# A change to a kernel

A Trainium2 kernel in Tile. Each change is traced through the code before it is run; then its result is given, and at the end why.

## The inputs

From the reference program:

~~~python
D_MODEL = 1024
BATCH = 1
SEQ = 512
DEPTH = 1
GRID_W = 64
CTX_LEN = 256
N_HEADS = 8
HEAD_DIM = 128
D_GDN = N_HEADS * HEAD_DIM
CONV_K = 5
GDN_CHUNK = 64
SGU_GROUPS = 8
SGU_GROUP_DIM = 128
D_SGU = SGU_GROUPS * SGU_GROUP_DIM
SGU_CHUNK = 128
ROWS_PER_CHUNK = SGU_CHUNK // GRID_W
N_EXPERT_GROUPS = 4
EXPERTS_PER_GROUP = 8
N_EXPERTS = N_EXPERT_GROUPS * EXPERTS_PER_GROUP
TOP_K = 2
D_EXPERT = 256
N_MOD = 6
EPS = 1e-6
COL_BETA = 3 * D_GDN
COL_A = COL_BETA + 2 * N_HEADS
COL_Z = COL_A + 2 * N_HEADS
COL_U = COL_Z + D_GDN
COL_V = COL_U + D_SGU
COL_GATE = COL_V + D_SGU
D_IN = COL_GATE + 2 * D_MODEL
kernel_name = 'hybrid_gdn_sgu_hmoe_dit_block'
~~~

The reference program's inputs, by name, type and shape:

~~~text
x: float32 [1, 512, 1024]
c: float32 [1, 1024]
ctx: float32 [1, 256, 1024]
c_ctx: float32 [1024]
ada_w: float32 [1, 1024, 6144]
ada_b: float32 [1, 6144]
norm_mix_g: float32 [1, 1024]
w_in: float32 [1, 1024, 8224]
conv_w: float32 [1, 5, 3072]
a_log: float32 [1, 2, 8]
dt_bias: float32 [1, 2, 8]
gdn_norm_g: float32 [1, 128]
sgu_ln_g: float32 [1, 1024]
sgu_ln_b: float32 [1, 1024]
sgu_w: float32 [1, 8, 128, 128]
sgu_b: float32 [1, 8, 128]
w_branch_a: float32 [1, 1024, 1024]
w_branch_b: float32 [1, 1024, 1024]
w_out: float32 [1, 1024, 1024]
norm_ffn_g: float32 [1, 1024]
router_group_w: float32 [1, 1024, 4]
router_group_b: float32 [1, 4]
router_expert_w: float32 [1, 1024, 32]
router_expert_b: float32 [1, 32]
expert_w1: float32 [1, 32, 1024, 256]
expert_w3: float32 [1, 32, 1024, 256]
expert_w2: float32 [1, 32, 256, 1024]
final_norm_g: float32 [1024]
~~~

## The kernel

This version passes the check below. Parts that the changes do not touch are left out, as marked.

~~~python
from contextlib import ExitStack
import numpy as np
import concourse.bass as bass
import concourse.tile as tile
from concourse import bass_utils, mybir
from concourse import bacc as _bacc
from concourse._compat import with_exitstack
F32 = mybir.dt.float32
F32R = mybir.dt.float32r
I32 = mybir.dt.int32
U32 = mybir.dt.uint32
AF = mybir.ActivationFunctionType
# ... lines 13 to 15 left out
MUL, ADD, SUB = ALU.mult, ALU.add, ALU.subtract
D = 1024
KT = 8
T = 512
# ... lines 20 to 23 left out
NCH = NCC + NLC
# ... lines 25 to 27 left out
def bc(ap, axis, n):
    shape = list(ap.shape)
    idx = [slice(None)] * len(shape)
    idx.insert(axis, None)
    shape.insert(axis, n)
    return ap[tuple(idx)].to_broadcast(shape)
class K:
    def __init__(self, ctx, tc, I, O):
        self.ctx, self.tc, self.nc, self.I, self.O = ctx, tc, tc.nc, I, O
        self.q = 0
        self.chain, self.cpos = [], 0
    def pool(self, name, bufs=1, space=None, es=None):
# ... lines 40 to 64 left out
        nc, I = self.nc, self.I
# ... lines 66 to 141 left out
    def rms_rows(self, xt, n, pool, pfx):
# ... lines 143 to 149 left out
        nc.scalar.activation(r, ps[:, :n], AF.Sqrt, scale=1.0 / D, bias=self.eps[:, 0:1])
# ... lines 151 to 158 left out
    def start(self):
        nc, I, c = self.nc, self.I, self.c
# ... lines 161 to 181 left out
        for k in range(2):
            s = c.tile([128, KT], F32, name=f"sc{k}")
            nc.vector.scalar_tensor_tensor(s, m[:, k, 8:16], 1.0, self.gmix, op0=ADD, op1=MUL)
            scs.append(s)
# ... lines 186 to 204 left out
    def gates(self):
# ... lines 206 to 222 left out
        nc.vector.tensor_tensor(a, pt[:, :, 0:8].rearrange("p n (d q) -> p n d q", d=2), bc(self.dtb, 1, NCH), op=ADD)
# ... lines 224 to 250 left out
        nc.vector.tensor_tensor(g.rearrange("p d n q -> p n d q"), sp, bc(na, 1, NCH), op=MUL)
# ... lines 252 to 300 left out
    def pair_front(self, q):
# ... lines 302 to 306 left out
        gr = F.tile([128, 2, NCH, 64], F32, tag="gr", name="gr")
        for k in range(2):
            for h in range(2):
                nc.sync.dma_start(gr[64 * h:64 * h + 64, k], bc(self.row_src(k, q, h, 0, NCH), 0, 64))
        for d in range(2):
            nc.gpsimd.tensor_tensor(gr[:, d], gr[:, d], bc(self.G[:, d, :, q], 2, 64), op=SUB)
        E = F.tile([128, NCH, 64], F32, tag="E", name="E")
        nc.vector.tensor_tensor(E, gr[:, 0], gr[:, 1], op=ALU.min)
        nc.scalar.activation(E, E, AF.Exp)
        for d in range(2):
            nc.gpsimd.tensor_tensor(gr[:, d], E, bc(self.nbeta[:, :, d, q], 2, 64), op=MUL)
        ss = {}
        for kind, base in (("k", 8), ("q", 0), ("v", 16)):
# ... lines 320 to 334 left out
            if kind != "v":
# ... lines 336 to 346 left out
                else:
                    nc.scalar.activation(r, ps[:, :nn], AF.Sqrt, bias=self.eps[:, 0:1])
                    nc.vector.reciprocal(r, r)
                    ktok, L, X = self.k_side(P, kT, r, gr)
# ... lines 351 to 358 left out
        nc.gpsimd.tensor_tensor(S[:, 1], S[:, 0], bc(self.mdn, 1, NLC), op=MUL)
        nc.gpsimd.tensor_tensor(S[:, 0], S[:, 0], bc(self.mup, 1, NLC), op=MUL)
# ... lines 361 to 367 left out
    def k_side(self, P, kT, rk, gr):
        nc, F = self.nc, self.fp
        ktok = P.tile([128, NCH, 128], F32, tag="ktok", name="ktok")
        for g in range(0, NCH, 4):
# ... lines 372 to 374 left out
            nc.vector.tensor_tensor(ktok[:, g:g + 4], pt, bc(rk[:, g:g + 4], 2, 128), op=MUL)
# ... lines 376 to 381 left out
        for n0, nn in ((0, 8), (8, 4)):
# ... lines 383 to 389 left out
            for d in range(2):
                nc.vector.tensor_tensor(L[:, n0:n0 + nn, d], pk[:, :nn], gr[:, d, n0:n0 + nn], op=MUL)
        X = self.subst(L)
        return ktok, L, X
    def subst(self, L):
# ... lines 395 to 410 left out
        for j in range(1, 31):
# ... lines 412 to 414 left out
            nc.vector.tensor_tensor(tv, bc(X[:, j + 1:, j], 2, j), bc(X[:, j, :j], 1, m), op=MUL)
# ... lines 416 to 458 left out
    def scan_step(self, c, step, d):
# ... lines 460 to 472 left out
        else:
            if not last:
                dec = P.tile([128, 2, 128], F32, tag=f"dec{d}", name="dec")
                nc.gpsimd.tensor_tensor(dec, st, bc(self.gl[:, :, d, n, q], 2, 128), op=MUL)
# ... lines 477 to 479 left out
            hops.append(i.ins)
# ... lines 481 to 486 left out
        hops.append(i.ins)
        ns = None
        if not last:
# ... lines 490 to 493 left out
            hops.append(nc.tensor.matmul(pu, c["ktok"][:, n, :], vd, start=True, stop=True).ins)
# ... lines 495 to 524 left out
    def pair_out(self, c):
# ... lines 526 to 537 left out
        nc.gpsimd.tensor_tensor(o, o, bc(r, 2, 128), op=MUL)
# ... lines 539 to 572 left out
    def sgu(self, bp, mp):
        nc, I = self.nc, self.I
# ... lines 575 to 580 left out
        nc.scalar.dma_start(t2, bc(I["bs"], 0, 128))
# ... lines 582 to 610 left out
        for g in range(8):
# ... lines 612 to 617 left out
            nc.vector.scalar_tensor_tensor(t.rearrange("p (n q) -> p n q", n=4), pm, lng[:, g:g + 1],
                                           bc(t2[:, g, :], 1, 4), op0=MUL, op1=ADD)
# ... lines 620 to 640 left out
    def col_row(self, name, col, pool, rpool=None):
# ... lines 642 to 648 left out
        row = (rpool or pool).tile([128, D], F32, name=name)
        nc.sync.dma_start(row, bc(d.rearrange("k p -> (k p)"), 0, 128))
        return row
    def load_wo(self, pool):
        nc = self.nc
        self.wo = []
        for kt in range(KT):
            raw = self.wp.tile([128, D], F32, tag="raw", bufs=3, name="woraw")
            nc.sync.dma_start(raw, self.I["wo"][128 * kt:128 * kt + 128])
            wh = pool.tile([128, D], F32R, name=f"woh{kt}")
            wl = pool.tile([128, D], F32R, name=f"wol{kt}")
            self.split(wh, wl, raw, nc.gpsimd if kt % 3 == 0 else nc.vector)
            self.wo.append((wh, wl))
    def tail_rows(self, pool):
        nc, I = self.nc, self.I
# ... lines 664 to 673 left out
        nc.scalar.dma_start(br, bc(I["br"], 0, 128))
        w3 = pool.tile([128, KT, 36], F32, name="w3")
        nc.gpsimd.tensor_tensor(w3, wr, bc(self.mods[1][:, 0, 8:16], 2, 36), op=MUL)
        nc.gpsimd.tensor_tensor(wr, wr, bc(sc, 2, 36), op=MUL)
# ... lines 678 to 682 left out
    def tail_mix(self, R3):
        nc, I, c = self.nc, self.I, self.c
# ... lines 685 to 690 left out
        h2d = self.dp.tile([T, D], F32, name="h2d")
        for n in range(4):
            x1 = op.tile([128, D], F32, tag="x1", bufs=2, name="x1")
# ... lines 694 to 716 left out
            h2 = op.tile([128, D], F32, tag="h2", bufs=self.H2, name="h2")
            ss = op.tile([128, 2], F32, tag="ss2", bufs=2, name="ss2")
            nc.scalar.activation(h2, x1, AF.Square, accum_out=ss[:, 0:1])
            nc.scalar.activation(ss[:, 1:2], ss[:, 0:1], AF.Sqrt, scale=1.0 / D, bias=self.eps[:, 0:1])
# ... lines 721 to 725 left out
            nc.scalar.dma_start(self.x1d[128 * n:128 * n + 128], x1)
# ... lines 727 to 731 left out
        self.xs = self.pool("xs")
        self.eh = self.pool("eh")
        self.xst = self.xs.tile([128, KT, 2 * T + 128], F32, name="xst")
        nc.gpsimd.memset(self.xst[:, :, 2 * T:], 0.0)
        self.route(lg)
    def first_max(self, p, w, tag, out=None):
# ... lines 738 to 742 left out
        nc.vector.tensor_tensor(eq, p, bc(mx, 2, n), op=ALU.is_equal)
        nc.vector.tensor_tensor(eq, eq, bc(w, 1, 4), op=MUL)
# ... lines 745 to 748 left out
    def route(self, lg):
# ... lines 750 to 764 left out
        row = rp.tile([128, 128], F32, name="row")
        iot(row, [[1, 128]])
        gl, le = lg[:, :, 0:4], lg[:, :, 4:36].rearrange("p n (g e) -> p n g e", g=4)
        gm, gi, geq = self.first_max(gl, w8[:, 4:8], "g")
        nc.vector.tensor_tensor(geq, geq, bc(gi, 2, 4), op=ALU.is_equal)
        t4 = rp.tile([128, 4, 4, 8], F32, name="t4")
        nc.vector.tensor_tensor(t4, le, bc(geq, 3, 8), op=MUL)
# ... lines 772 to 775 left out
        nc.vector.tensor_tensor(eq, eq, bc(i1, 2, 8), op=ALU.is_equal)
        nc.vector.scalar_tensor_tensor(li, eq, -3.0e38, li, op0=MUL, op1=ADD)
        l2, _, _ = self.first_max(li, w8, "b", ei[:, 1])
        nc.vector.scalar_tensor_tensor(ei, bc(gi, 1, 2), 8.0, ei, op0=MUL, op1=ADD)
        e8 = ei.rearrange("p k n -> p (k n)")
        OH = rp.tile([128, 8, 32], BF, name="OH")
        nc.vector.tensor_tensor(OH, bc(we, 1, 8), bc(e8, 2, 32), op=ALU.is_equal)
        LT = rp.tile([128, 8, 32], BF, name="LT")
        nc.vector.tensor_tensor(LT, bc(e8, 2, 32), bc(we, 1, 8), op=ALU.is_gt)
# ... lines 785 to 790 left out
        slot = rp.tile([128, 2, 4, 32], F32, name="slot")
        nc.vector.tensor_tensor(slot, OH.rearrange("p (k n) e -> p k n e", k=2), bc(pr, 1, 2), op=MUL)
        pos = rp.tile([128, 2, 4], F32, name="pos")
        nc.vector.tensor_reduce(pos, slot, axis=X, op=ADD)
# ... lines 795 to 804 left out
        nc.vector.tensor_tensor(ge, bc(p8, 2, 9), bc(thr, 1, 8), op=ALU.is_ge)
# ... lines 806 to 809 left out
        for i in range(0, 8, 4):
            nc.vector.tensor_tensor(ohr[:, i:i + 4], bc(row, 1, 4), bc(r8[:, i:i + 4], 2, 128), op=ALU.is_equal)
# ... lines 812 to 814 left out
        for o in range(2):
            nc.gpsimd.tensor_tensor(jt[:, o], ohj, bc(self.tokn[:, o], 2, 8), op=MUL)
# ... lines 817 to 829 left out
        for i, t in enumerate((de, ce)):
            nc.gpsimd.tensor_tensor(slot.rearrange("p k n e -> p (k n) e"), OH, bc(t, 1, 8), op=MUL)
# ... lines 832 to 841 left out
        nc.vector.tensor_tensor(eg, gl, bc(gm, 2, 4), op=SUB)
# ... lines 843 to 851 left out
        for j in range(8):
            xg = rp.tile([128, D], F32, tag="xg", bufs=self.XG, name="xg")
# ... lines 854 to 858 left out
            nc.scalar.copy(self.xst[:, 0:4, 128 * j:128 * j + 128], pt[:, 0:4])
            nc.vector.tensor_copy(self.xst[:, 4:8, 128 * j:128 * j + 128], pt[:, 4:8])
# ... lines 861 to 864 left out
    def moe_setup(self):
# ... lines 866 to 882 left out
        self.ysort = self.dp.tile([32 * CAP + 2 * T, D], F32, name="ysort")
    def zeros(self, pool):
# ... lines 885 to 891 left out
        z = bc(z, 1, 8)
        return [lambda e=e: nc.sync.dma_start(v[e:e + g, a:], z) for e in range(0, 32, g)] + \
            [lambda e=e: nc.sync.dma_start(w[e], z) for e in range(2 * T // 128)]
    def eraw_tile(self, name):
        return self.er.tile([128, 2048], F32, tag="eraw", bufs=self.ER, name=name)
    def expert_load(self, e):
        nc = self.nc
        for k in range(3):
            if (e, k) in self.eraw or (e, k) in self.parts:
                continue
            r = self.eraw_tile("eraw")
            nc.sync.dma_start(r, self.I["we"][e, k])
            self.eraw[e, k] = r
    def expert_split(self, e):
        nc = self.nc
        for k in range(3):
# ... lines 908 to 911 left out
            for h in range(2):
# ... lines 913 to 920 left out
                self.parts[e, k].append((hi, lo))
    def expert(self, e):
        nc, ew = self.nc, self.ew
# ... lines 924 to 933 left out
        xw = self.xst[:, :, win]
# ... lines 935 to 939 left out
        hid = ew.tile([128, 256], F32, tag="hid", bufs=2, name="hid")
# ... lines 941 to 944 left out
            nc.tensor.transpose(pt[:, j, :], hid[:, 128 * j:128 * j + 128], self.ident)
        hh = ew.tile([128, 2, 128], F32R, tag="hh", bufs=2, name="hh")
        hl = ew.tile([128, 2, 128], F32R, tag="hl", bufs=2, name="hl")
        nc.scalar.copy(hh, pt)
        nc.vector.tensor_tensor(hl, pt, hh.bitcast(F32), op=SUB)
        p2 = self.psm.tile([128, 2, 512], F32, tag="p2", bufs=2, name="p2")
        for h in range(2):
            w2 = lambda i: (lambda kt: parts[2][kt][i][:, 512 * h:512 * h + 512])
            self.mm3(p2[:, h, :], lambda kt: hh[:, kt, :], lambda kt: hl[:, kt, :], w2(0), w2(1), kts=2)
        y = ew.tile([128, D], F32, tag="ey", bufs=self.EY, name="ey")
        nc.vector.tensor_tensor(y, p2.rearrange("p a b -> p (a b)"), self.m5, op=MUL)
        n = nc.values_load(self.cnti[0:1, e:e + 1], engines=(ET.SP,), min_val=0, max_val=T,
                           skip_runtime_bounds_check_because="an expert has at most T tokens")
        for a, b in self.PIECES:
            kw = dict(cond=n > a) if a else {}
            nc.sync.dma_start(self.ysort[CAP * e + a:CAP * e + b], y[a:b], **kw)
    def overflow(self):
        nc, tc, ew = self.nc, self.tc, self.ew
        mx = ew.tile([1, 1], I32, name="mx")
        nc.vector.tensor_reduce(mx, self.count[0:1, :], axis=mybir.AxisListType.X, op=ALU.max)
        v = nc.values_load(mx, min_val=0, max_val=T, skip_runtime_bounds_check_because="an expert has at most T tokens")
        with tc.If(v > 128):
            pidx = ew.tile([128, 1], F32, name="pidx")
            nc.gpsimd.iota(pidx, pattern=[[0, 1]], base=0, channel_multiplier=1, allow_small_or_imprecise_dtypes=True)
            dst = ew.tile([128, 3, 32], I32, name="dst")
            tkd = self.dp.tile([2 * T + 3 * 128 + 128, 1], I32, name="tkd")
            zt = ew.tile([128, 4], I32, name="zt")
            nc.vector.memset(zt, 0)
            nc.sync.dma_start(tkd[2 * T:].rearrange("(j p) o -> p (j o)", p=128), zt)
            nc.sync.dma_start(tkd[:2 * T].rearrange("(j p) o -> p (j o)", p=128), self.tki)
            for w in range(3):
                a = ew.tile([128, 32], F32, tag="ova", name="ova")
                nc.vector.tensor_scalar(a, self.count, pidx, -128.0 * (w + 1), op0=SUB, op1=ADD)
                nc.vector.tensor_scalar(a, a, 0.0, 1048576.0, op0=ALU.is_le, op1=MUL)
                nc.vector.tensor_tensor(a, a, self.off, op=ADD)
                nc.vector.tensor_scalar(a, a, pidx, 128.0 * (w + 1) + 32 * CAP, op0=ADD, op1=ADD)
                nc.vector.tensor_copy(dst[:, w, :], a)
            for w in range(3):
                with tc.For_i(0, 32, 1) as e:
                    self.expert_dyn(e, w, dst, tkd)
    def expert_dyn(self, e, w, dst, tkd):
        nc, ew = self.nc, self.ew
        ET = mybir.EngineType
        o = nc.values_load(self.offi[0:1, bass.ds(e, 1)], engines=(ET.SP,), min_val=0, max_val=2 * T,
                           skip_runtime_bounds_check_because="a count of the 2 T assignments")
        di = ew.tile([128, 1], I32, tag="di", name="di")
        nc.vector.tensor_copy(di, dst[:, w, bass.ds(e, 1)])
        si = ew.tile([128, 1], I32, tag="dsi", name="dsi")
        nc.sync.dma_start(si, tkd[bass.ds(o + 128 * (w + 1), 128), :])
        raw = []
        for k in range(3):
            r = self.eraw_tile("draw")
            nc.sync.dma_start(r, self.I["we"][bass.ds(e, 1), k].rearrange("o p f -> (o p) f"))
            raw.append(r)
        xg = ew.tile([128, D], F32, tag="ey", bufs=self.EY, name="dxg")
        nc.gpsimd.indirect_dma_start(out=xg, out_offset=None, in_=self.h2d,
                                     in_offset=bass.IndirectOffsetOnAxis(ap=si, axis=0))
        buf = self.eraw_tile("dbuf").rearrange("p (k t) -> p k t", t=128)
        xT, hT = buf[:, 0:KT], buf[:, KT:KT + 2]
        for k in range(KT):
            pt = self.ps.tile([128, 128], F32, tag="ms", bufs=2, name="dpt")
            nc.tensor.transpose(pt, xg[:, 128 * k:128 * k + 128], self.ident)
            nc.vector.tensor_copy(xT[:, k, :], pt)
        p13 = self.ps.tile([128, 512], F32, tag="wx", bufs=2, name="dp13")
        for k in range(KT):
            nc.tensor.matmul(p13, xT[:, k, :], raw[k // 4][:, 512 * (k % 4):512 * (k % 4) + 512],
                             start=k == 0, stop=k == KT - 1)
        hid = ew.tile([128, 256], F32, tag="hid", bufs=2, name="dhid")
        nc.scalar.activation(hid, p13[:, 0:256], AF.Silu)
        nc.vector.tensor_tensor(hid, hid, p13[:, 256:512], op=MUL)
        for k in range(2):
            pt = self.ps.tile([128, 128], F32, tag="ms", bufs=2, name="dpt2")
            nc.tensor.transpose(pt, hid[:, 128 * k:128 * k + 128], self.ident)
            nc.vector.tensor_copy(hT[:, k, :], pt)
        y = ew.tile([128, D], F32, tag="ey", bufs=self.EY, name="dy")
        for h in range(2):
            p2 = self.ps.tile([128, 512], F32, tag="wx", bufs=2, name="dp2")
            for k in range(2):
                nc.tensor.matmul(p2, hT[:, k, :], raw[2][:, 1024 * k + 512 * h:1024 * k + 512 * h + 512],
                                 start=k == 0, stop=k == 1)
# ... lines 1025 to 1032 stand in the diff
        for n in range(0, 4, 2):
            x = self.eraw_tile("x1r").rearrange("p (k d) -> p k d", k=2)
# ... lines 1035 to 1040 stand in the diff
                nc.gpsimd.indirect_dma_start(out=y[:, k, :], out_offset=None, in_=self.ysort,
                                             in_offset=bass.IndirectOffsetOnAxis(ap=self.posi[:, 4 * k + n:4 * k + n + 1], axis=0))
            a, x = y[:, 0, :], xs[n]
            nc.vector.scalar_tensor_tensor(a, a, self.gate[:, 0, n:n + 1], x, op0=MUL, op1=ADD)
            nc.vector.scalar_tensor_tensor(a, y[:, 1, :], self.gate[:, 1, n:n + 1], a, op0=MUL, op1=ADD)
# ... lines 1046 to 1052 stand in the diff
                if h:
                    nc.vector.tensor_scalar(a[:, hs], x[:, hs], ss[:, 1:2], None, op0=MUL)
                else:
                    nc.scalar.activation(a[:, hs], x[:, hs], AF.Copy, scale=ss[:, 1:2])
            nc.sync.dma_start(self.O["out"][128 * n:128 * n + 128], a)
    def run(self):
        nc, tc = self.nc, self.tc
        self.dp = self.pool("dram", space=DRAM)
        self.c = self.pool("const")
        self.ps = self.pool("psm", space=PSUM)
        L0, L1, L2, L3, L5, R1, R3 = (ExitStack() for _ in range(7))
        right = lambda: tc.using_default_side("right")
        self.wp = self.pool("wp", es=L1)
        self.hx = self.pool("hx", es=L0)
        self.k = self.pool("first", es=L5)
        self.consts()
        self.moe_setup()
        self.xhi = self.hx.tile([128, KT, T], F32R, name="xhi")
        self.xlo = self.hx.tile([128, KT, T], F32R, name="xlo")
        with right():
            hc = self.pool("hc", es=R1)
        self.chi = hc.tile([128, KT, TC], F32R, name="chi")
        self.clo = hc.tile([128, KT, TC], F32R, name="clo")
        self.psc = self.pool("psc", space=PSUM, es=L2)
        self.start()
        self.gates()
        L5.close()
        self.hp = self.pool("hp", es=L2)
        L4 = ExitStack()
        h1 = self.pool("hq1", es=L2)
        self.hq = [self.pool("hq0", es=L4), h1]
        with right():
            self.xp = self.pool("xp", es=R1)
            self.cp = self.pool("cp", es=R1)
            self.fp = self.pool("fp", es=R1)
        self.vd = [self.hp.tile([128, 2, 128], F32, name=f"vd{d}") for d in range(2)]
        self.Tm = [self.hq[k].tile([128, 2, NCH, 64], F32, name=f"Tm{k}") for k in range(2)]
        for t in self.vd + self.Tm:
            nc.gpsimd.memset(t, 0.0)
        self.yd, self.zd, self.ysd = {}, {}, []
        self.gd = self.dp.tile([16, 128, T], F32, name="gd")
        self.fills = [lambda q=q, h=h: self.col_z(q, h) for q in range(NP) for h in range(2)]
        self.fills += [lambda j=j: self.col_gate(j) for j in list(range(8, 16)) + list(range(8))]
        self.zero = self.zeros(self.hp)
        prev = None
        for q in range(NP):
            if prev:
                self.pair_scans(prev)
            prev = self.pair_front(q)
        R1.close()
        L4.close()
        self.pair_scans(prev)
        self.fill(100)
        es = ExitStack()
        with right():
            bp = self.pool("bp", es=es)
            mp = self.pool("mp", es=es)
        hi, lo = self.sgu(bp, mp)
        md = self.dp.tile([8, 128, T], F32, name="md")
        for j in range(8):
            t = self.branch(j, 8 + j, self.I["wb"][j], hi, lo, bp)
            nc.scalar.dma_start(md[j], t)
        es.close()
        L2.close()
        L0.close()
        with right():
            rm = self.pool("rm", es=R3)
        self.mhi = rm.tile([128, 8, T], F32R, name="mhi")
        self.mlo = rm.tile([128, 8, T], F32R, name="mlo")
        self.tail_rows(rm)
        yp = self.pool("yp", es=L3)
        yhi, ylo = self.load_split([self.yd[k // 2][:, k % 2] for k in range(8)], yp)
        for j in range(8):
            t = self.branch(j, j, self.I["wa"][j], yhi, ylo, yp)
            b = yp.tile([128, T], F32, tag="mb", bufs=2, name="mb")
            nc.scalar.dma_start(b, md[j])
            nc.vector.tensor_tensor(t, t, b, op=ADD)
            self.split(self.mhi[:, j, :], self.mlo[:, j, :], t)
        self.load_wo(rm)
        L3.close()
        L1.close()
        self.ep = self.pool("ep")
        self.x1d = self.dp.tile([T, D], F32, name="x1d")
        self.er = self.pool("er")
        self.eraw, self.parts = {}, {}
        for e in range(3):
            self.expert_load(e)
        self.tail_mix(R3)
        self.ew = self.pool("ew")
        for e in range(32):
            for k in range(4):
# ... lines 1144 to 1149 stand in the diff
         sgu_ln_g, sgu_ln_b, sgu_w, sgu_b, w_branch_a, w_branch_b, w_out, norm_ffn_g,
         router_group_w, router_group_b, router_expert_w, router_expert_b,
         expert_w1, expert_w3, expert_w2, final_norm_g):
    A = lambda t: np.ascontiguousarray(np.asarray(t))
    cm = lambda t: A(np.asarray(t).T.reshape(KT, 128, -1).transpose(1, 0, 2))
    col = lambda v: A(np.asarray(v).reshape(-1, 128).T)
    tiles = lambda w: A(np.asarray(w).reshape(KT, 128, -1, 128).transpose(2, 1, 0, 3))
    w = np.asarray(w_in)[0]
    I = {}
    I["xt"] = cm(np.asarray(x)[0])
    I["ct"] = cm(np.asarray(ctx)[0])
    cc = np.zeros((128, KT, 32), np.float32)
    cc[:, :, 0] = col(np.asarray(c)[0])
    cc[:, :, 1] = col(c_ctx)
    I["cc"] = cc
    I["adaw"] = A(np.asarray(ada_w)[0].reshape(KT, 128, 3, 2, 2, 512).transpose(2, 0, 3, 1, 4, 5))
    I["adab"] = col(np.asarray(ada_b)[0])
    I["gmix"] = col(np.asarray(norm_mix_g)[0])
    I["gffn"] = col(np.asarray(norm_ffn_g)[0])
    I["win"] = np.concatenate([tiles(w[:, :3072]), tiles(w[:, 3104:])], 0)
    wba = np.zeros((D, 128), np.float32)
    dup = np.zeros((2, 128, 2, NP), np.float32)
    for h in range(2):
        for q in range(NP):
            for d in range(2):
                src = d * H + 2 * q + h
                wba[:, 32 * h + 4 * d + q] = w[:, 3072 + 16 + src]
                wba[:, 32 * h + 8 + 4 * d + q] = w[:, 3072 + src]
                dup[0, 64 * h:64 * h + 64, d, q] = np.asarray(a_log)[0, d, 2 * q + h]
                dup[1, 64 * h:64 * h + 64, d, q] = np.asarray(dt_bias)[0, d, 2 * q + h]
    I["wba"] = tiles(wba)[0]
    I["alog"], I["dtb"] = A(dup[0]), A(dup[1])
    I["convw"] = A(np.asarray(conv_w)[0].reshape(5, 24, 128).transpose(2, 1, 0))
    I["gng"] = col(np.asarray(gdn_norm_g)[0])
    I["wst"] = A(np.asarray(sgu_w)[0].transpose(2, 0, 1))
    I["bs"] = A(np.asarray(sgu_b)[0])
    I["lng"] = col(np.asarray(sgu_ln_g)[0])
    I["lnb"] = col(np.asarray(sgu_ln_b)[0])
    I["wa"] = tiles(np.asarray(w_branch_a)[0])
    I["wb"] = tiles(np.asarray(w_branch_b)[0])
    I["wo"] = A(np.asarray(w_out)[0])
    I["x"] = A(np.asarray(x)[0])
    wr = np.concatenate([np.asarray(router_group_w)[0], np.asarray(router_expert_w)[0]], 1)
    I["wr"] = A(wr.reshape(KT, 128, 36).transpose(1, 0, 2))
    I["br"] = np.concatenate([np.asarray(router_group_b)[0], np.asarray(router_expert_b)[0]])
    I["fg"] = A(final_norm_g)
    w13 = np.concatenate([np.asarray(expert_w1)[0], np.asarray(expert_w3)[0]], 2)
    w13 = w13.reshape(32, 2, 4, 128, 512).transpose(0, 1, 3, 2, 4).reshape(32, 2, 128, 2048)
    w2 = np.asarray(expert_w2)[0].reshape(32, 2, 128, D).transpose(0, 2, 1, 3).reshape(32, 1, 128, 2048)
    I["we"] = np.concatenate([w13, w2], 1)
    return I
@with_exitstack
def tile_block(ctx: ExitStack, tc: tile.TileContext, I, O):
    K(ctx, tc, I, O).run()
def kernel(**inputs):
    arrays = pack(**inputs)
    nc = _bacc.Bacc("TRN2", target_bir_lowering=False, num_devices=1)
    I = {k: nc.dram_tensor(k, v.shape, F32, kind="ExternalInput").ap() for k, v in arrays.items()}
    out = nc.dram_tensor("out", (T, D), F32, kind="ExternalOutput").ap()
    with tile.TileContext(nc, schedule_with_timeline_sim=True) as tc:
        tile_block(tc, I, {"out": out})
    r = bass_utils.run_bass_kernel_spmd(nc, [arrays], core_ids=[0])
    return np.asarray(r.results[0]["out"]).reshape(1, T, D)
~~~

## The check

Each version is built for the chip and then run in the instruction-level simulator with its race detector on. The run must end, and the outputs must be finite and agree with the reference within bounds. A version can fail by a data race, a semaphore race, a deadlock, NaN or inf, wrong values, a read of memory that it has not written, or a refusal by the build. The simulator fills memory that was never written with NaN and refuses most reads of bytes that still belong to an earlier tile. Tile gives a tile its slot at its first write; tiles of one tag take their slots in the order in which the code first writes them, while other ready work may be reordered; a deadlock over slots is found when the kernel is built. The race detector takes semaphore waits and drains, with what follows from them, as order. Queue order serves between TensorE's matmuls and transposes, except in the row-tile case below; on another engine it does not order a compute instruction's write after an earlier compute instruction's read, whatever the distance. It also counts as data races, when nothing orders them, two engines on one PSUM bank and 32-partition quadrant, reads included; two matmuls from different row tiles of one tiling mode into one bank and quadrant; and two Pool instructions in which different Q7 cores both read or both write the same 16 partitions, the cores being counted from each operand's start partition. A wait on an engine's compute instruction covers its earlier compute instructions. Most reads of SBUF or PSUM bytes last written under another tensor's name are refused, padding included.

## Change 1, to the kernel above

~~~diff
--- before.py
+++ after.py
@@ -1025,8 +1025,8 @@
             nc.vector.tensor_tensor(y[:, 512 * h:512 * h + 512], p2, self.m5[:, 512 * h:512 * h + 512], op=MUL)
         nc.gpsimd.indirect_dma_start(out=self.ysort, out_offset=bass.IndirectOffsetOnAxis(ap=di, axis=0),
                                      in_=y, in_offset=None, bounds_check=32 * CAP + 2 * T - 1, oob_is_err=False)
-    def combine(self):
-        nc, I, ew = self.nc, self.I, self.ew
+    def combine_load(self):
+        nc, I = self.nc, self.I
         gr = self.eraw_tile("fgr")[:, 0:D]
         nc.scalar.dma_start(gr, bc(I["fg"], 0, 128))
         xs = []
@@ -1035,6 +1035,10 @@
             for k in range(2):
                 nc.sync.dma_start(x[:, k], self.x1d[128 * (n + k):128 * (n + k) + 128])
                 xs.append(x[:, k])
+        self.gr, self.xs4 = gr, xs
+    def combine(self):
+        nc, ew = self.nc, self.ew
+        gr, xs = self.gr, self.xs4
         for n in range(4):
             y = self.eraw_tile("yk").rearrange("p (k d) -> p k d", k=2)
             for k in range(2):
@@ -1046,7 +1050,7 @@
             ss = ew.tile([128, 2], F32, tag="fss", bufs=2, name="fss")
             nc.scalar.activation(y[:, 1, :], a, AF.Square, accum_out=ss[:, 0:1])
             nc.scalar.activation(ss[:, 1:2], ss[:, 0:1], AF.Sqrt, scale=1.0 / D, bias=self.eps[:, 0:1])
-            nc.vector.tensor_tensor(x, a, gr, op=MUL)
+            (nc.gpsimd if n < 3 else nc.vector).tensor_tensor(x, a, gr, op=MUL)
             nc.vector.reciprocal(ss[:, 1:2], ss[:, 1:2])
             for h in range(2):
                 hs = slice(512 * h, 512 * h + 512)
@@ -1144,6 +1148,7 @@
                 if e + k < 32:
                     self.expert_load(e + k)
             self.expert(e)
+        self.combine_load()
         self.overflow()
         self.combine()
 def pack(x, c, ctx, c_ctx, ada_w, ada_b, norm_mix_g, w_in, conv_w, a_log, dt_bias, gdn_norm_g,
~~~

### Trace

1. The hunks in order:
 - `combine` is split. `combine_load` takes `fgr` (half of one `eraw` slot) and two `x1r` tiles, filled by one scalar DMA and four sync DMAs.
 - `self.gr, self.xs4` carry them into `combine`.
 - `x = a * gr` moves to `nc.gpsimd` for n = 0, 1, 2 and stays on Vector for n = 3.
 - `run` calls `combine_load` after expert 31 and before `overflow`.

2. Names. `combine_load` uses `nc`, `I`, `bc` and `self.eraw_tile`. `combine` uses `nc`, `ew`, `gr`, `xs`; its printed lines no longer use `I`. In `combine`, `I` appeared only in the moved part, so no name is lost.

3. Moved reads of `x1d`. The writer is `nc.scalar.dma_start(self.x1d[128 * n:128 * n + 128], x1)` in `tail_mix`, n = 0..3, rows 0..511. `tail_mix` runs before the expert loop. The new reads cover rows 128*(n+k): n = 0 gives 0 and 128, n = 2 gives 256 and 384. Every row is written, and the DRAM tile dependency is tracked. `overflow` never writes `x1d`, so reading earlier gives the same bytes.

4. Should anything else have moved with the reads? The gathers from `self.ysort` stay inside `combine`, after `overflow`, whose scatter `indirect_dma_start(out=self.ysort ...)` adds the overflow rows. That order is preserved.

5. Slots of `eraw`. Each is 2048*4 = 8192 bytes. `fgr`, `x1r`(0), `x1r`(2) are first written before `overflow` and last read in `combine`, so three slots stay taken across the If and its loops. One trip of `expert_dyn` first writes `draw` for k = 0, 1, 2, then `dbuf` while `raw[2]` is still needed by the last matmuls: four live. The peak inside the loop is 3 + 4 = 7, where it was 4.

6. Does the tag have seven? `bufs=self.ER`, and ER is in a left-out line. Printed use: `for e in range(3): self.expert_load(e)` places nine raw tiles before `tail_mix`, and the loop asks for up to e+3. At e = 0 the request includes expert 3; in the steady state with expert e already in `parts`, raws of e+1, e+2, e+3 are again nine. That prefetch pattern points to about nine slots, 72 KiB, but is not proof; fewer slots would merely delay the prefetch. With nine, seven fit and two are spare. With six or fewer, `dbuf` or a `draw` would wait on a slot released only after the loop, a cycle found at build. This stays an open risk.

7. Trips of the loop: w = 0, e = 0 takes four slots; they are released after the last matmul and `hT` read of that body. A middle trip w = 1, e = 16 and the last w = 2, e = 31 run the same body with the same slots. The held three are touched by none of them. If the If is not taken, the held tiles are still filled, since their DMAs lie outside it.

8. `combine`, slots. With three held, `yk` needs at least one more; n = 0..3 rotate. This is the same demand as before the change.

9. The Pool product. Operands `x`, `a`, `gr` are SBUF fp32 with shape [128, 1024], so the rule in the Trainium skill's PSUM page that GpSimd cannot touch PSUM is not met. All start at partition 0, so each Q7 core keeps its own 16 partitions against neighbouring Pool work.

10. Is `x` ordered? For n = 0 the Vector instruction `nc.vector.scalar_tensor_tensor(a, a, self.gate[:, 0, n:n + 1], x, ...)` reads x, the second one writes `a`, then Pool reads `a` and writes `x`. The Pool instruction depends on the second Vector result; a wait on it covers the earlier read too. Afterwards Vector and ScalarE read `x[:, hs]` and write `a[:, hs]`; those read Pool's `x`, so the Pool read of `a` has finished. ScalarE's Square also reads `a`, and the later write to `a` depends on `ss`, derived from it. Tile emits these waits from tile accesses.

11. n = 3 on Vector follows the old path. `gr` is only read by both engines. n = 0 and n = 1 write different halves of one `x1r` tile. The arithmetic is the same fp32 product, so values do not move materially. Pool shares a port pair with Vector, which costs time only.

12. Space: no tile is added and no size changes, so each pool keeps its extent. Neighbours on the sync queue are expert 31's `ysort` stores before and overflow's loads after; the new DMAs wait on slots freed by splits of raws, which do not depend on them.

13. Weighing. Data order and operands close. The riskiest new access is the holding of three `eraw` slots over `expert_dyn`; `for e in range(3): self.expert_load(e)` suggests a depth of nine against a need of seven. The forecast is a pass, with a slot deadlock at build as the alternative.

Verdict before the run: it passes the check (chance of passing: 77 in 100).

### Result

The version deadlocked.

~~~text
DeadlockException: Deadlock detected!
Tile draw_11675 (needed by I-11629, BassTileConditionalBlock from kernel.py::966) is waiting for a slot of tag 'eraw' of pool 'er' (bufs=7); only 3 of that tag's slots are held (by fgr_11612, x1r_11614, x1r_11617), but this control-flow block can't start until as many are free as its body uses.
If the tiles on a line above must be live at the same time, raise bufs= for their tag or give some of them another tag.
  line 1214, in kernel: with tile.TileContext(nc, schedule_with_timeline_sim=True) as tc:
~~~

## Trying a fix

The tag `eraw` has `bufs=7`, and `fgr`, `x1r` and `x1r` hold three slots, so four are free when the `tc.If` block of `overflow` must start. Step 5 counted a peak of four, but the message asks for as many free slots as the block's body uses. The Python loop over `w` traces `expert_dyn` three times, each with three `draw` tiles and one `dbuf`: twelve requests, which likely claim all seven slots. The held tiles are last read in `combine`, after the block, so their slots never come free before it. The call of `combine_load` before `overflow` set this off. A repair has to keep the early loads outside `eraw`. `self.xst` has 8 * 1152 = 9216 fp32 per partition, the loads need 5 * 1024 = 5120, and neither `overflow` nor `combine` touches it.

~~~diff
--- before.py
+++ after.py
@@ -1028,9 +1028,10 @@
     def combine_load(self):
         nc, I = self.nc, self.I
-        gr = self.eraw_tile("fgr")[:, 0:D]
+        v = self.xst.rearrange("p k t -> p (k t)")
+        gr = v[:, 0:D]
         nc.scalar.dma_start(gr, bc(I["fg"], 0, 128))
         xs = []
         for n in range(0, 4, 2):
-            x = self.eraw_tile("x1r").rearrange("p (k d) -> p k d", k=2)
+            x = v[:, D * (n + 1):D * (n + 3)].rearrange("p (k d) -> p k d", k=2)
             for k in range(2):
                 nc.sync.dma_start(x[:, k], self.x1d[128 * (n + k):128 * (n + k) + 128])
~~~

No `eraw` slot is held over the block, so its demand meets seven free slots, as before the change. `gr` takes elements 0 to 1023 of `xst`, the four rows of `x` take 1024 to 5119, and no space is added. The new risk is the write over `xst` after the experts' reads through `win`, likely at a register offset; Tile orders them within the tile. The Pool product, not yet run, is the other risk. A pass is expected. Chance of passing: 88 in 100.

The patched version passed the check.

The run confirms that the block starts once the loads lie in `xst`, and the Pool product passed with it; the patched version was not run on a chip. The patch cures the fault. It gives up loads that start before the experts' last reads of `xst`. "A repair has to keep the early loads outside `eraw`" is too strong: the message also names raising `bufs=`. The demand of seven and the register offset of `win` were guesses at what is not printed.

## Why change 1 failed

A `tc.If` is scheduled as one unit and starts when the free slots of a tag cover its body's use, so a tile first written before it and last read after it lowers what it can start with. The rule comes from the tool's message; the exact demand is not printed, but it exceeds four, and it is at most seven, since the version before the change and the patched one both pass with `bufs=7`.

Before change 1 `fgr` and the `x1r` tiles were requested in `combine`, after `overflow`. None of them was held across the block.

On a chip. The build stops while the instructions are being ordered, so no program exists and nothing reaches a chip.

The trace in hindsight. Step 5 saw the three held tiles but took the need of one `expert_dyn` trip, "four live", for the need of the block. Step 7 repeated this by letting w = 0, 1 and 2 reuse "the same slots".

The printed `for w in range(3)` inside `tc.If` should have raised the question of how many slots must be free at the block's start.

Step 6 estimated nine slots from the prefetch pattern, where the tag has seven. Its threshold, "With six or fewer", was wrong as well, since seven already deadlocks. Step 13 rested its forecast on both numbers, "a depth of nine against a need of seven". The alternative verdict, a slot deadlock at build, was the right kind, but it was reached through slot depth and not the block's entry condition. Step 12 had the space right, and the patched version adds none either.

To carry over. When a change keeps tiles of a tag live across a `tc.If` whose body uses that tag, compare the slots left free with the number of slots that the whole body uses, all unrolled loops included, and not with the live peak of one trip. That number need not be the count of the tiles requested: this body requests twelve and starts with seven slots free.
